# A change to a kernel

A Trainium2 kernel in raw Bass. Each change is traced through the code before it is run; then its result is given, and at the end why.

## The inputs

From the reference program:

~~~python
D_MODEL = 1024
BATCH = 1
SEQ = 512
DEPTH = 2
N_MIXERS = 2
N_LAYERS_A = (DEPTH + N_MIXERS - 1) // N_MIXERS
N_LAYERS_B = DEPTH // N_MIXERS
LRU_WIDTH = D_MODEL
LRU_HEADS = 4
LRU_HEAD_DIM = LRU_WIDTH // LRU_HEADS
CONV_WIDTH = 4
LRU_C = 8.0
MIN_RAD = 0.9
MAX_RAD = 0.999
POOL_WINDOWS = (2, 4, 8, 16)
POOL_GROUPS = len(POOL_WINDOWS)
POOL_GROUP_DIM = D_MODEL // POOL_GROUPS
D_FF = 4 * D_MODEL
N_MOD = 6
EPS = 1e-6
GRID_W = 64
HEAD_DIM = 64
NA_HEADS = 6
NA_WIN_H = 8
NA_WIN_W = 16
A_WIDTH = NA_HEADS * HEAD_DIM
MLA_HEADS = 6
MLA_Q_RANK = 256
MLA_KV_RANK = 128
MLA_NOPE = 64
MLA_ROPE = 32
MLA_QK = MLA_NOPE + MLA_ROPE
MLA_V = 64
B_WIDTH = MLA_HEADS * MLA_V
ROPE_THETA = 10000.0
Q_BLOCK = 128
CONV_GROUPS = 4
CONV_CH = CONV_GROUPS * HEAD_DIM
CONV_W = 3
C_WIDTH = CONV_CH
D_MIX = A_WIDTH + B_WIDTH + C_WIDTH
IN_SIZES = (A_WIDTH, A_WIDTH, A_WIDTH, MLA_Q_RANK, MLA_KV_RANK, MLA_ROPE, C_WIDTH, C_WIDTH, C_WIDTH)
IN_COLS = sum(IN_SIZES)
N_EXPERTS = 16
def setup_inputs(seed=0):
    out = dict(first_inputs(seed))
    for name, value in second_inputs(seed + 1).items():
        if name != "x":
            out[name + "_2"] = value
    return out
def setup_inputs(seed=0):
    import zlib
    import numpy as np
    out = dict(_drawn_inputs(seed))
    spreads = {}
    factors = {'lru_b_y': 3.88,
     'lru_b_in': 2.736,
     'lru_conv_b': 2.758,
     'lru_b_a': 8.0,
     'lru_b_x': 8.0,
     'lru_b_out': 3.597,
     'q_norm_a_2': 4.64,
     'k_norm_a_2': 5.401,
     'cq_norm_2': 4.184,
     'q_norm_b_2': 4.882,
     'k_norm_b_2': 4.885,
     'b_router_2': 5.633}
    for name, (base, spread) in spreads.items():
        noise = np.random.default_rng([zlib.crc32(name.encode()), seed]).standard_normal(out[name].shape)
        drawn = base * np.exp(spread * noise) if base else spread * noise
        out[name] = jnp.asarray(drawn.astype(out[name].dtype))
    for name, factor in factors.items():
        out[name] = (out[name] * factor).astype(out[name].dtype)
    return out
~~~

## The kernel

This version passes the check below. Parts that the changes do not touch are left out, as marked.

~~~python
from contextlib import ExitStack
import concourse.bass as bass
from concourse import mybir
F32 = mybir.dt.float32
U32 = mybir.dt.uint32
ACT = mybir.ActivationFunctionType
ALU = mybir.AluOpType
AX = mybir.AxisListType
P = 128
D = 1024
S = 512
KC = D // P
TC = S // P
FF = 4096
FC = FF // P
DEPTH = 2
EPS = 1e-6
WINDOWS = (2, 4, 8, 16)
PAD = 16
GRID = 64
NA_HEADS, HD = 6, 64
A_W = NA_HEADS * HD
RPB_H, RPB_W = 15, 31
TOEP = 2 * GRID - 1
B_HEADS, QK, NOPE, ROPE, VD = 6, 96, 64, 32, 64
QR, KVR = 256, 128
CONV = 256
EXPERTS, CAP, EFF = 16, 64, 1024
SLOT = 4096
GELU_C = 0.7978845608028654
VROWS = 35
DVE_LAYER = 173
ROW_A = dict(norm_mix_g=0, norm_ffn_g=16, lru_b_y=32, lru_b_in=40, lru_conv_w=48, lru_conv_b=80,
             lru_b_a=88, lru_b_x=96, lru_lambda=104, lru_b_out=112, pool_scale=120)
B_MOD, B_FINAL, B_C, B_ROWS = 0, 96, 104, 112
G_MIX, G_FFN, G_OUT, G_CQ, G_CKV, G_CONV, G_QA, G_KA = 0, 8, 16, 24, 26, 27, 33, 34
C_ID, C_FLIP, C_MASK, C_COS, C_SIN, C_INV, C_N = 0, 128, 256, 320, 384, 448, 512
class Chain:
    def __init__(self, eng, sem):
        self.eng, self.sem, self.n, self.loops = eng, sem, 0, []
    def value(self):
        v = self.n
        for reg, per in self.loops:
            v = reg * per + v
        return v
    def __call__(self, ins):
        self.n += 1
        ins.then_inc(self.sem, 1)
        self.eng.wait_ge(self.sem, self.value())
    def enter(self, reg, per):
        self.loops.append((reg, per))
        return self.n
    def leave(self, n0, count):
        reg, per = self.loops.pop()
        assert self.n - n0 == per, (self.n - n0, per)
        self.n = n0 + per * count
class Settle:
    def __init__(self, eng, sem):
        self.eng, self.sem = eng, sem
    def __call__(self):
        self.eng.sem_inc(self.sem, 1)
    def wait_ge(self, sem, value):
        self.eng.wait_ge(sem, value)
        if not isinstance(value, int):
            self()
def R1_IN(s, f):
    if s:
        return 16 * (f + 1)
    return 16 * (f + 1) + (112 if f >= 2 else 0) + (48 if f >= 7 else 0)
def one(ap):
    return ap.rearrange("p a n -> p (a n)")
def program(nc, a, out):
    with ExitStack() as ctx:
        def sb(name, shape, dt=F32):
            return ctx.enter_context(nc.sbuf_tensor(name, shape, dt))
        def sem(name):
            return ctx.enter_context(nc.semaphore(name))
        arena = sb("arena", [P, 50176])
        def at(lo, n, pat=None, **kw):
            v = arena[:, lo:lo + n]
            return v.rearrange(pat, **kw) if pat else v
        ps = ctx.enter_context(nc.psum_tensor("ps", [P, 8, 512], F32))
# ... lines 83 to 89 left out
        modc = sb("modc", [P, 96])
# ... lines 91 to 115 left out
        R = 32768
# ... lines 117 to 123 left out
        W = R + 11776
# ... lines 125 to 163 left out
        toep = nc.dram_tensor("toep", (DEPTH, NA_HEADS * RPB_H * TOEP), F32, kind="Internal").ap()
        xn_dram = nc.dram_tensor("xn_rows", (S, D), F32, kind="Internal").ap()
# ... lines 166 to 168 left out
        names = """const_in vecB_in vecA_in vec2_in x_in toep_zero rpb_in toep_out
          vec_T vec_cols xr_T x_done cond_t cond mod_sum mod_ps mod_cols
          sq_done ss_done inv_done rstd_done hn_part h_done
          lam lru_const
# ... lines 173 to 183 left out
        sm = {n: sem(n) for n in names}
# ... lines 185 to 192 left out
        F_FFN = ([3, 3, 3, 2], [8, 7, 7, 6])
        O_FFN = (0, 1)
        R1_FILLS = (12, 11, 11, 10)
        USES = [9, 9, 17, 17, 18, 18]
# ... lines 197 to 205 left out
            def fill(s, dst, src):
                if fills[s] >= 1:
                    sp.wait_ge(r1_used[s], fills[s])
                fills[s] += 1
                sp.dma_start(dst, src).then_inc(r1_in[s], 16)
            def k_rows(w, c0, c1, k0=0, k1=KC):
                return w.rearrange("(k p) n -> p k n", p=P)[:, k0:k1, c0:c1]
            def slot(s, k):
                return ring1[s].rearrange("p (k n) -> p k n", k=k)
# ... lines 215 to 231 left out
            def ffn(l):
                f0, o = F_FFN[l], O_FFN[l]
                settle()
                with sp.Fori(0, 2) as i:
                    for b in range(4):
                        s = (o + b) % 4
                        sp.wait_ge(r1_used[s], i + f0[s])
                        sp.dma_start(slot(s, KC), a["ffn_w1"][l].rearrange("(k p) n -> p k n", p=P)
                                     [:, :, bass.ds(i * 2048 + 512 * b, 512)]).then_inc(r1_in[s], 16)
                settle()
                with sp.Fori(0, 2) as i:
                    for b in range(4):
                        s = (o + b) % 4
                        sp.wait_ge(r1_used[s], i + (f0[s] + 2))
                        sp.dma_start(slot(s, FC), a["ffn_w2"][l].rearrange("(k p) n -> p k n", p=P)
                                     [:, :, bass.ds(i * 512 + P * b, P)]).then_inc(r1_in[s], 16)
# ... lines 248 to 273 left out
                def bias_tiles(h, i):
                    src = toep[bass.ds(l, 1), bass.ds(h * (RPB_H * TOEP), RPB_H * TOEP)]
                    for q in range(2):
                        view = bass.AP(src.tensor, src.offset + (1 - q) * TOEP, [[1, GRID], [1, 13 * TOEP + GRID]])
                        sp.dma_start(bias[i][q * GRID:(q + 1) * GRID].rearrange("p r n -> p (r n)")
                                     [:, 0:13 * TOEP + GRID], view).then_inc(bias_in[i], 16)
# ... lines 280 to 310 left out
                def half(e):
                    return e // 2 if isinstance(e, int) else pair_i
# ... lines 313 to 321 left out
        def _(act):
            settle = Settle(act, sm["settled"])
            def A(out, in_, *args, **kw):
                if settling:
                    settle()
                return nc.scalar.activation(out, in_, *args, **kw)
# ... lines 328 to 342 left out
            def second_vectors(l):
                o = l * VROWS
                for n, r, k in (("norm_mix_2", G_MIX, 8), ("norm_ffn_2", G_FFN, 8), ("out_norm_2", G_OUT, 8),
                                ("cq_norm_2", G_CQ, 2), ("ckv_norm_2", G_CKV, 1)):
                    act.dma_start(vrow[o + r:o + r + k, 2, :],
                                  a[n][l].rearrange("(r p) -> r p", p=P)).then_inc(sm["vec2_in"], 16)
                act.dma_start(vrow[o + G_CONV:o + G_CONV + 6, 2, :],
                              a["conv_w_2"][l].rearrange("w (r p) -> (w r) p", p=P)).then_inc(sm["vec2_in"], 16)
                for n, r in (("q_norm_a_2", G_QA), ("k_norm_a_2", G_KA)):
                    for i in range(2):
                        act.dma_start(vrow[o + r:o + r + 1, 2, HD * i:HD * i + HD],
                                      a[n][l:l + 1, :]).then_inc(sm["vec2_in"], 16)
# ... lines 355 to 362 left out
            def second_tables():
# ... lines 364 to 374 left out
                for l in range(DEPTH):
                    act.dma_start(toep[l].rearrange("(r c) -> r c", c=TOEP), toep_sb[0:90, l, 0:TOEP]).then_inc(sm["toep_out"], 16)
            def norm(u):
                for k in range(KC):
                    act.wait_ge(sm["x_done"], 8 * u + k + 1)
                    A(squares[u][:, k, :], xT[:, k, :], ACT.Square).then_inc(sm["sq_done"], 1)
                act.wait_ge(sm["inv_done"], u + 1)
                A(tmp[1], tmp[0], ACT.Sqrt).then_inc(sm["rstd_done"], 1)
                if u == 4:
                    return
                l, g, sh = u // 2, 5 + u, (0, 3)[u % 2]
                for k in range(KC):
                    act.wait_ge(sm["hn_part"], 8 * u + k + 1)
                    dst = hp[:, k, PAD:] if u == 2 else hT[:, k, :]
                    A(dst, hT[:, k, :], ACT.Identity, scale=small[:, g, k:k + 1],
                      bias=modc[:, l * 48 + sh * 8 + k:l * 48 + sh * 8 + k + 1]).then_inc(sm["h_done"], 1)
            norm(0)
            second_tables()
            settling.append(1)
# ... lines 394 to 405 left out
            def x_in(c, b):
                act.wait_ge(sm["xi_ps"], c + 1)
                A(one(xr[:, bass.ds(c, 1), 3:515]), ps[:, b, :], ACT.Identity,
                  bias=vA[:, bass.ds(c + 40, 1)]).then_inc(sm["xi_sb"], 1)
            def gates(c, j):
                t, n0 = tmp[2 + j], c * 3
                act.wait_ge(sm["gate_ps"], c + 1)
                A(t, ps[:, 2 + 2 * j, :], ACT.Tanh, scale=0.5, bias=small[:, 3, bass.ds(c, 1)]).then_inc(sm["gate_act"], 1)
                act.wait_ge(sm["gate_act"], n0 + 1)
                A(one(xr[:, bass.ds(c, 1), 0:512]), t, ACT.Tanh, scale=small[:, 10, bass.ds(c, 1)],
                  bias=small[:, 10, bass.ds(c, 1)]).then_inc(sm["gate_act"], 1)
                act.wait_ge(sm["gate_free"], c + 1)
                A(tmp[4 + j], ps[:, 3 + 2 * j, :], ACT.Tanh, scale=0.5, bias=small[:, 4, bass.ds(c, 1)]).then_inc(sm["gate_act"], 1)
# ... lines 419 to 435 left out
            def ffn(l):
                with act.Fori(0, 2) as i:
                    for b, j in ((b, j) for b in range(4) for j in range(4)):
                        c = i * 16 + (4 * b + j)
                        act.wait_ge(sm["f1_ps"], c + (l * 32 + 1))
                        if j == 3:
                            act.sem_inc(r1_used[(O_FFN[l] + b) % 4], 1)
                        act.wait_ge(sm["u_free"], c + (l * 32 + 3))
                        A(tmp[2 + j % 2], ps[:, j, :], ACT.Relu).then_inc(sm["relu_done"], 1)
            norm(1)
            ffn(0)
            norm(2)
            norm(3)
            ffn(1)
            norm(4)
            act.wait_ge(sm["toep_out"], 32)
            with act.Fori(0, DEPTH) as l:
# ... lines 453 to 456 left out
                def norm2(w):
                    for t in range(TC):
                        if w == 1:
                            act.wait_ge(sm["x_added"], l * 8 + (2 * t + 2))
                        A(xn[:, t, :], x_tok[:, t, :], ACT.Square, accum_out=st[:, t:t + 1]).then_inc(sm["n_ss"], 1)
                    act.wait_ge(sm["n_inv"], l * 2 + (w + 1))
                    A(st[:, 8:12], st[:, 4:8], ACT.Sqrt).then_inc(sm["n_rstd"], 1)
                    for k in range(KC):
                        act.wait_ge(sm["xt_ps"], l * 16 + (8 * w + k + 1))
                        A(hnT[:, k, :], ps[:, 4 + k % 2, :], ACT.Copy,
                          scale=gain[:, (G_MIX, G_FFN)[w] + k:(G_MIX, G_FFN)[w] + k + 1]).then_inc(sm["hn_ready"], 1)
# ... lines 468 to 473 left out
                def head_root(i):
                    act.wait_ge(sm["qk_ss"], l * 2 + (i + 1))
                    A(st[:, 48:96], st[:, 48:96], ACT.Sqrt).then_inc(sm["qk_r"], 1)
# ... lines 477 to 503 left out
                def stage(kind, p, dp, steps):
                    for i in steps:
                        act.wait_ge(sm["st_T"], l * 18 + p * (2, 4)[kind] + ((0, 6)[kind] + (2, 4)[kind] * dp + i + 1))
                        if kind == 0:
                            for rows, h in ((slice(0, P), 0),) if i == 0 else ((slice(0, HD), 0), (slice(HD, P), 1)):
                                ins = A((qT, kT)[i][rows, h, :], ps[rows, 4 + i, :], ACT.Copy,
                                        scale=gain[rows, G_QA + i:G_QA + i + 1])
                            ins.then_inc(sm["st_copied"], 1)
                        else:
                            A((qT, kT)[i // 2][0:QK, i % 2, :], ps[0:QK, 4 + i % 2, :], ACT.Copy).then_inc(sm["st_copied"], 1)
                    if steps[-1] == (1, 3)[kind]:
                        act.sem_inc(sm["stage_free"], 1)
# ... lines 516 to 534 left out
                    with act.Fori(0, 2) as p:
                        pair(kind, p, (kind, p, 1))
                    pair(kind, 2, (1, 0, 0) if kind == 0 else None)
                act.wait_ge(sm["m_ss"], l + 1)
                A(st[:, 16:24], st[:, 16:24], ACT.Sqrt).then_inc(sm["m_r"], 1)
                for c in range(6):
                    act.wait_ge(sm["mt_ps"], l * 6 + (c + 1))
                    A(hnT[:, c, :], ps[:, 4 + c % 2, :], ACT.Copy, scale=gain[:, G_OUT + c:G_OUT + c + 1]).then_inc(sm["mt_copied"], 1)
                norm2(1)
                act.dma_start(out_t, x_tok).then_inc(sm["acc_saved"], 16)
                act.wait_ge(sm["xn_done"], l * 8 + 8)
                act.dma_start(xn_dram.rearrange("(t p) d -> p t d", p=P), xn).then_inc(sm["xn_saved"], 16)
                act.wait_ge(sm["lg_max"], l + 1)
                A(lg.rearrange("p t e -> p (t e)"), lg.rearrange("p t e -> p (t e)"), ACT.Exp).then_inc(sm["lg_exp"], 1)
                with act.Fori(0, EXPERTS // 2) as i:
                    for b in range(2):
                        n = l * 16 + i * 2 + b
                        act.wait_ge(sm["g_ps"], n + 1)
                        if b == 0:
                            act.sem_inc(r2_used[1], 1)
                        A(hidt[b], ps[:, 2 * b, :], ACT.Tanh, scale=0.5).then_inc(sm["g_tanh"], 1)
                        act.wait_ge(sm["ht_ps"], n + 1)
                        A(hT2[b].rearrange("p k n -> p (k n)"), ps[:, 4, :], ACT.Copy).then_inc(sm["ht_copied"], 1)
                act.wait_ge(sm["put_free"], l * 16 + 18)
                act.dma_start(x_tok, out_t).then_inc(sm["x_ready"], 16)
            act.wait_ge(sm["x_ready"], 48)
        @block.vector
        def _(dve):
            V = nc.vector
            chain = Chain(dve, sm["dve_step"])
            settle = Settle(dve, sm["settled"])
            mul, add, sub = ALU.mult, ALU.add, ALU.subtract
            chain(V.memset(ones[:, :], 1.0))
            V.memset(toep_sb[:, :, :], 0.0).then_inc(sm["toep_zero"], 1)
            dve.wait_ge(sm["vec_T"], 1)
            V.tensor_copy(vB[:, :], ps[:, 5, 0:B_ROWS]).then_inc(sm["vec_cols"], 1)
            for k in range(KC):
                dve.wait_ge(sm["xr_T"], k + 1)
                V.tensor_copy(xT[:, k, :], ps[:, k % 4, :]).then_inc(sm["x_done"], 1)
            dve.wait_ge(sm["vec_cols"], 1)
            dve.wait_ge(sm["cond_t"], 1)
            cond = small[:, 5 + 8, :]
            chain(V.scalar_tensor_tensor(small[:, 14, :], small[:, 0, :], 1.0, vB[:, B_C:B_C + 8], add, mul))
            V.tensor_scalar(cond, small[:, 14, :], 0.5, None, mul).then_inc(sm["cond"], 1)
            dve.wait_ge(sm["cond"], 1)
            dve.wait_ge(sm["vec_T"], 2)
            V.tensor_copy(vA[:, :], ps[:, 4, 0:P]).then_inc(sm["vec_cols"], 1)
            dve.wait_ge(sm["vec_cols"], 2)
            dve.wait_ge(sm["lam"], 2)
            e, z, z2, q = small[:, 2, :], small[:, 11, :], small[:, 12, :], small[:, 14, :]
            chain(V.tensor_scalar(z, e, 2.0, None, add))
            chain(V.reciprocal(z, z))
            chain(V.tensor_tensor(z, z, e, mul))
            chain(V.tensor_tensor(z2, z, z, mul))
            chain(V.tensor_scalar(q, z2, 1.0 / 15, None, mul))
            for n in (13, 11, 9, 7, 5, 3):
                chain(V.scalar_tensor_tensor(q, q, 1.0 / n, z2, add, mul))
            chain(V.scalar_tensor_tensor(q, q, 1.0, z, add, mul))
            chain(V.tensor_scalar(z2, vA[:, 104:112], -1.0, 0.0, mul, ALU.max))
            chain(V.scalar_tensor_tensor(z, q, 2.0, z2, mul, add))
            V.tensor_scalar(small[:, 10, :], z, -2.0, None, mul).then_inc(sm["lru_const"], 1)
            for j in range(2):
                for half in range(2):
                    dve.wait_ge(r1_in[2 * j + half], 16)
                    w = ring1[2 * j + half].rearrange("p (k n) -> p k n", k=4)
                    for kk in range(4):
                        k = 4 * half + kk
                        if k == 0:
                            ins = V.tensor_scalar(acc0[j], w[:, kk, :], cond[:, 0:1], None, mul)
                        else:
                            ins = V.scalar_tensor_tensor(acc0[j], w[:, kk, :], cond[:, k:k + 1], acc0[j], mul, add)
                        if kk == 3:
                            ins.then_inc(r1_used[2 * j + half], 1)
                            dve.wait_ge(r1_used[2 * j + half], 1)
                        else:
                            chain(ins)
            def mod_columns(n):
                l, j = divmod(n, 6)
                dve.wait_ge(sm["mod_ps"], n + 1)
                V.tensor_tensor(modc[:, 8 * n:8 * n + 8], ps[:, 7, 8 * n:8 * n + 8], vB[:, 8 * n:8 * n + 8], add) \
                    .then_inc(sm["mod_cols"], 1)
                if j in (1, 4):
                    dve.wait_ge(sm["mod_cols"], n + 1)
                    u = 2 * l + (j == 4)
                    g = (0, 16)[j == 4] + 8 * l
                    V.scalar_tensor_tensor(small[:, 5 + u, :], modc[:, 8 * n:8 * n + 8], 1.0, vA[:, g:g + 8], add, mul) \
                        .then_inc(sm["gain_done"], 1)
            def mean_square(u):
                dve.wait_ge(sm["ss_done"], u + 1)
                chain(V.tensor_scalar(tmp[0], ps[:, 6, :], 1.0 / D, EPS, mul, add))
                V.reciprocal(tmp[0], tmp[0]).then_inc(sm["inv_done"], 1)
            def norm(u):
                if u >= 1:
                    mean_square(u)
                dve.wait_ge(sm["rstd_done"], u + 1)
                for k in range(KC):
                    if u < 4:
                        V.tensor_tensor(hT[:, k, :], xT[:, k, :], tmp[1], mul).then_inc(sm["hn_part"], 1)
                    else:
                        V.scalar_tensor_tensor(hT[:, k, :], xT[:, k, :], vB[:, B_FINAL + k:B_FINAL + k + 1],
                                               tmp[1], mul, mul).then_inc(sm["fin_done"], 1)
            mean_square(0)
            mod_columns(0)
            mod_columns(1)
            dve.wait_ge(sm["gain_done"], 1)
            V.memset(xr[:, :, 0:3], 0.0)
            norm(0)
            with dve.Fori(0, 2) as i:
                n0 = chain.enter(i, 4)
                for b in range(4):
                    c, t = i * 4 + b, tmp[2 + b % 2]
                    g = one(gelu_b[:, bass.ds(c, 1), :])
                    dve.wait_ge(sm["y_sq"], c + 1)
                    chain(V.tensor_scalar(t, t, 0.044715, 1.0, mul, add))
                    V.tensor_tensor(t, t, g, mul).then_inc(sm["y_arg"], 1)
                    dve.wait_ge(sm["y_tanh"], c + 1)
                    V.scalar_tensor_tensor(g, t, 1.0, g, add, mul)
                chain.leave(n0, 2)
            mod_columns(2)
            dve.wait_ge(sm["vec_T"], 3)
            V.tensor_copy(v2[:, :], ps[:, 4, 0:DEPTH * VROWS]).then_inc(sm["vec_cols"], 1)
            def conv(c):
                dve.wait_ge(sm["xi_sb"], c + 1)
                o = one(xc[:, bass.ds(c, 1), :])
                chain(V.tensor_scalar(o, one(xr[:, bass.ds(c, 1), 0:512]), vA[:, bass.ds(c + 48, 1)],
                                      vA[:, bass.ds(c + 80, 1)], mul, add))
                for w in range(1, 4):
                    ins = V.scalar_tensor_tensor(o, one(xr[:, bass.ds(c, 1), w:w + 512]), vA[:, bass.ds(c + (48 + 8 * w), 1)],
                                                 o, mul, add)
                    if w < 3:
                        chain(ins)
                    else:
                        ins.then_inc(sm["conv_done"], 1)
            def recur(h, j):
                c = h * 2 + j
                T = one(xr[:, bass.ds(c, 1), 0:512])
                v = one(gate_v[:, bass.ds(c, 1), :])
                dve.wait_ge(sm["gate_ps"], h * 2 + 2)
                dve.wait_ge(sm["gate_act"], c * 3 + 3)
                V.scalar_tensor_tensor(v, tmp[4 + j], 1.0, one(xc[:, bass.ds(c, 1), :]), add, mul) \
                    .then_inc(sm["gate_free"], 1)
                dve.wait_ge(sm["gate_free"], c + 3)
                chain(V.tensor_scalar(tmp[0], T, -1.0, 1.0, mul, add))
                chain(V.reciprocal(tmp[0], tmp[0]))
                V.tensor_tensor(v, v, tmp[0], mul)
                chain(V.scalar_tensor_tensor(one(xc[:, bass.ds(c, 1), :]), T, 1.0, tmp[0], add, mul))
                V.tensor_scalar(T, T, -1.0, 1e-30, mul, ALU.max).then_inc(sm["neg_done"], 1)
            conv(0)
            conv(1)
            with dve.Fori(0, 2) as h:
                n0 = chain.enter(h, 12)
                conv(h * 2 + 2)
                conv(h * 2 + 3)
                dve.wait_ge(sm["conv_done"], h * 2 + 4)
                recur(h, 0)
                recur(h, 1)
                chain.leave(n0, 2)
            mod_columns(3)
            conv(6)
            conv(7)
            dve.wait_ge(sm["conv_done"], 8)
            for h in (2, 3):
                recur(h, 0)
                recur(h, 1)
            mod_columns(4)
            with dve.Fori(0, KC) as c:
                n0 = chain.enter(c, 2)
                h, v = one(xr[:, bass.ds(c, 1), 0:512]), one(gate_v[:, bass.ds(c, 1), :])
                dve.wait_ge(sm["sqrt_done"], c + 1)
                chain(V.tensor_tensor(v, v, h, mul))
                chain(V.tensor_tensor_scan(h, one(xc[:, bass.ds(c, 1), :]), v, 0.0, mul, add))
                V.scalar_tensor_tensor(one(hT[:, bass.ds(c, 1), :]), h, 0.5, one(gelu_b[:, bass.ds(c, 1), :]), mul, mul).then_inc(sm["z_done"], 1)
                chain.leave(n0, KC)
            for c in range(KC):
                dve.wait_ge(sm["wo_ps"], c + 1)
                t = tmp[2 + c % 2]
                chain(V.tensor_scalar(t, ps[:, c % 4, :], vA[:, 112 + c:113 + c], modc[:, 16 + c:17 + c], add, mul))
                V.tensor_tensor(xT[:, c, :], xT[:, c, :], t, add).then_inc(sm["x_done"], 1)
            for s in (1, 2):
                dve.sem_inc(r1_used[s], 1)
            def ffn(l):
                with dve.Fori(0, 8) as i:
                    for j in range(4):
                        c = i * 4 + j
                        dve.wait_ge(sm["relu_done"], c + (32 * l + 1))
                        V.tensor_tensor(one(u2[:, bass.ds(c, 1), :]), tmp[2 + j % 2], ps[:, j, :], mul).then_inc(sm["u_free"], 1)
                if l == 0:
                    mod_columns(6)
                    mod_columns(7)
                    mod_columns(8)
                with dve.Fori(0, 2) as i:
                    for b in range(4):
                        c = i * 4 + b
                        x = one(xT[:, bass.ds(c, 1), :])
                        dve.wait_ge(sm["f2_ps"], c + (8 * l + 1))
                        dve.sem_inc(r1_used[(O_FFN[l] + b) % 4], 1)
                        V.scalar_tensor_tensor(x, ps[:, b, :], modc[:, bass.ds(c + (48 * l + 40), 1)], x, mul, add) \
                            .then_inc(sm["x_done"], 1)
            mod_columns(5)
            norm(1)
            ffn(0)
            mod_columns(9)
            mod_columns(10)
            chain(V.tensor_tensor(small[:, 9, :], modc[:, 64:72], vA[:, 120:128], mul))
            V.memset(hp[:, :, 0:PAD], 0.0)
            for i in range(2):
                V.memset(pw[i][:, :, 0:PAD], 0.0)
            norm(2)
            for g, win in enumerate(WINDOWS):
                dve.wait_ge(sm["h_done"], 16 + 2 * g + 2)
                if g >= 1:
                    dve.wait_ge(sm["pool_done"], g)
                src = x0 = hp[:, 2 * g:2 * g + 2, :]
                w, n = 1, 0
                while w < win:
                    dst = pw[n % 2]
                    chain(V.tensor_tensor(dst[:, :, PAD:], src[:, :, PAD:], src[:, :, PAD - w:PAD + S - w], add))
                    src, w, n = dst, 2 * w, n + 1
                inv = const[:, C_INV + 16 * g:C_INV + 16 * g + 16].unsqueeze(1).to_broadcast([P, 2, 16])
                V.scalar_tensor_tensor(hT[:, 2 * g:2 * g + 2, 16:], src[:, :, PAD + 16:], 1.0 / win,
                                       x0[:, :, PAD + 16:], mul, sub)
                chain(V.tensor_tensor(src[:, :, PAD:PAD + 16], src[:, :, PAD:PAD + 16], inv, mul))
                V.tensor_tensor(hT[:, 2 * g:2 * g + 2, 0:16], src[:, :, PAD:PAD + 16], x0[:, :, PAD:PAD + 16], sub) \
                    .then_inc(sm["pool_done"], 1)
            for c in range(KC):
                dve.wait_ge(sm["wp_ps"], c + 1)
                V.scalar_tensor_tensor(xT[:, c, :], ps[:, c % 4, :], small[:, 9, c:c + 1], xT[:, c, :], mul, add) \
                    .then_inc(sm["x_done"], 1)
            dve.sem_inc(r1_used[0], 1)
            mod_columns(11)
            norm(3)
            ffn(1)
            norm(4)
            for t in range(TC):
                for half in range(2):
                    n = 2 * t + half
                    dve.wait_ge(sm["fin_T"], n + 1)
                    ins = V.tensor_copy(x_tok[:, t, 512 * half:512 * half + 512], ps[:, n % 4, :])
                    ins.then_inc(sm["fin_copied"], 1)
            dve.wait_ge(sm["fin_copied"], 8)
            chain(V.memset(st[:, 156:157], 0.0))
            V.tensor_copy(st[:, 157:158], st[:, 156:157]).then_inc(sm["x_ready"], 16)
            with dve.Fori(0, DEPTH) as l:
                c0 = chain.enter(l, DVE_LAYER)
                gain = st[:, 96:96 + VROWS]
                def norm2(w):
                    dve.wait_ge(sm["n_ss"], l * 8 + (4 * w + 4))
                    chain(V.tensor_scalar(st[:, 4:8], st[:, 0:4], 1.0 / D, EPS, mul, add))
                    V.reciprocal(st[:, 4:8], st[:, 4:8]).then_inc(sm["n_inv"], 1)
                    dve.wait_ge(sm["n_rstd"], l * 2 + (w + 1))
                    for t in range(TC):
                        V.tensor_scalar(xn[:, t, :], x_tok[:, t, :], st[:, 8 + t:9 + t], None, mul).then_inc(sm["xn_done"], 1)
                norm2(0)
                dve.wait_ge(sm["proj_copied"], l * 16 + 16)
                chain(V.tensor_tensor(p3sq, p3[:, :, 0:384], p3[:, :, 0:384], mul))
                V.tensor_reduce(st[:, 16:20], p3sq[:, :, 0:QR], AX.X, add)
                chain(V.tensor_reduce(st[:, 20:24], p3sq[:, :, QR:], AX.X, add))
                V.tensor_scalar(st[:, 16:20], st[:, 16:20], 1.0 / QR, EPS, mul, add)
                chain(V.tensor_scalar(st[:, 20:24], st[:, 20:24], 1.0 / KVR, EPS, mul, add))
                V.reciprocal(st[:, 16:24], st[:, 16:24]).then_inc(sm["c_ss"], 1)
                dve.wait_ge(sm["c_r"], l + 1)
                for t in range(TC):
                    V.tensor_scalar(p3[:, t, 0:QR], p3[:, t, 0:QR], st[:, 24 + t:25 + t], None, mul)
                    V.tensor_scalar(p3[:, t, QR:384], p3[:, t, QR:384], st[:, 28 + t:29 + t], None, mul).then_inc(sm["c_normed"], 1)
                for h in range(B_HEADS):
                    ins = V.tensor_copy(kb[:, :, h, NOPE:], p3[:, :, 384:416])
                ins.then_inc(sm["kr_copied"], 1)
                qa12 = qk.rearrange("p t (h d) -> p (t h) d", d=HD)
                chain(V.tensor_tensor(normsq, qk.rearrange("p t d -> p (t d)"), qk.rearrange("p t d -> p (t d)"), mul))
                chain(V.tensor_reduce(st[:, 48:96], normsq.rearrange("p (h d) -> p h d", d=HD), AX.X, add))
                chain(V.tensor_scalar(st[:, 48:96], st[:, 48:96], 1.0 / HD, EPS, mul, add))
                V.reciprocal(st[:, 48:96], st[:, 48:96]).then_inc(sm["qk_ss"], 1)
                dve.wait_ge(sm["qk_r"], l * 2 + 1)
                chain(V.tensor_tensor(qa12, qa12, st[:, 48:96].unsqueeze(2).to_broadcast([P, 48, HD]), mul))
                dve.wait_ge(sm["p2_copied"], l * 16 + 16)
                sq = normsq[:, 0:2304]
                for i, x in enumerate((qb, kb)):
                    flat = x.rearrange("p t h d -> p (t h d)")
                    chain(V.tensor_tensor(sq, flat, flat, mul))
                    chain(V.tensor_reduce(st[:, 48 + 24 * i:72 + 24 * i], sq.rearrange("p (h d) -> p h d", d=QK), AX.X, add))
                chain(V.tensor_scalar(st[:, 48:96], st[:, 48:96], 1.0 / QK, EPS, mul, add))
                V.reciprocal(st[:, 48:96], st[:, 48:96]).then_inc(sm["qk_ss"], 1)
                dve.wait_ge(sm["qk_r"], l * 2 + 2)
                for i, x in enumerate((qb, kb)):
                    v = x.rearrange("p t h d -> p (t h) d")
                    chain(V.tensor_tensor(v, v, st[:, 48 + 24 * i:72 + 24 * i].unsqueeze(2).to_broadcast([P, 24, QK]), mul))
                    g = qkg[:, i, bass.ds(l, 1), :].to_broadcast([P, 24, QK])
                    chain(V.tensor_tensor(v, v, g, mul))
                    x1, x2 = x[:, :, :, NOPE:NOPE + 16], x[:, :, :, NOPE + 16:]
                    cos = const[:, C_COS:C_COS + 64].rearrange("p (t n) -> p t n", t=TC).unsqueeze(2).to_broadcast([P, TC, B_HEADS, 16])
                    sin = const[:, C_SIN:C_SIN + 64].rearrange("p (t n) -> p t n", t=TC).unsqueeze(2).to_broadcast([P, TC, B_HEADS, 16])
                    V.tensor_tensor(ropet[0], x1, cos, mul)
                    V.tensor_tensor(ropet[1], x2, sin, mul)
                    V.tensor_tensor(ropet[2], x2, cos, mul)
                    chain(V.tensor_tensor(ropet[3], x1, sin, mul))
                    V.tensor_tensor(x1, ropet[0], ropet[1], sub)
                    ins = V.tensor_tensor(x2, ropet[2], ropet[3], add)
                    if i == 0:
                        chain(ins)
                    else:
                        ins.then_inc(sm["qk_normed"], 1)
                V.memset(cu[:, :, 0:1], 0.0)
                V.memset(cu[:, :, 513:514], 0.0)
                for j in range(2):
                    dve.wait_ge(sm["conv_copied"], l * 6 + (3 * j + 3))
                    chain(V.tensor_tensor(cu[:, j, 1:513], cv[:, 4 + j, :], cv[:, j, :], mul))
                    w = [gain[:, G_CONV + 2 * k + j:G_CONV + 2 * k + j + 1] for k in range(3)]
                    chain(V.tensor_scalar(oc[:, j, :], cu[:, j, 0:512], w[0], None, mul))
                    chain(V.scalar_tensor_tensor(oc[:, j, :], cu[:, j, 1:513], w[1], oc[:, j, :], mul, add))
                    chain(V.scalar_tensor_tensor(oc[:, j, :], cu[:, j, 2:514], w[2], oc[:, j, :], mul, add))
                    chain(V.tensor_tensor(oc[:, j, :], oc[:, j, :], cv[:, 2 + j, :], mul))
                    V.tensor_tensor(cvs[:, j, :], oc[:, j, :], oc[:, j, :], mul).then_inc(sm["conv_sq"], 1)
                dve.wait_ge(sm["conv_sq"], l * 2 + 2)
                V.memset(kT[HD:P, 0, :], 0.0)
                V.memset(kT[0:HD, 1, :], 0.0).then_inc(sm["conv_out"], 1)
                dve.wait_ge(sm["cs_ps"], l + 1)
                chain(V.tensor_scalar(cvs[:, 0, :], ps[:, 6, :], 1.0 / CONV, EPS, mul, add))
                V.reciprocal(cvs[:, 0, :], cvs[:, 0, :]).then_inc(sm["c_inv"], 1)
                dve.wait_ge(sm["c_rstd"], l + 1)
                V.scalar_tensor_tensor(oc[:, 0, :], oc[:, 0, :], gain[:, G_OUT + 6:G_OUT + 7], cvs[:, 1, :], mul, mul)
                chain(V.scalar_tensor_tensor(oc[:, 1, :], oc[:, 1, :], gain[:, G_OUT + 7:G_OUT + 8], cvs[:, 1, :], mul, mul))
                def heads(kind):
# ... lines 857 to 860 left out
                        def out_tile(i):
                            hh, t = divmod(i, 4)
                            dve.wait_ge(sm["o_ps"], n + (i + 1))
                            if kind == 0:
                                dst = one(qk[:, t:t + 1, bass.ds(p * 128 + 64 * hh, 64)])
                            else:
                                dst = one(qb[:, t, bass.ds(p * 2 + hh, 1), 0:VD])
                            V.tensor_scalar(dst, ps[:, 6 + i % 2, 0:64], st[:, 144 + i:145 + i], None, mul) \
                                .then_inc(sm["o_done"], 1)
# ... lines 870 to 980 left out
        def _(pe):
# ... lines 982 to 994 left out
            tr(ps[:, 4, 0:P], vrow[:, 0, :], ident).then_inc(sm["vec_T"], 1)
            def mod_sum(n):
                src = acc0[n] if n < 2 else mod_acc[n % 2]
                if n >= 1:
                    pe.wait_ge(sm["mod_cols"], n)
                if n < 2:
                    pe.wait_ge(r1_used[2 * n + 1], 1)
                else:
                    pe.wait_ge(sm["mod_sum"], n - 1)
                for k in range(KC):
                    ins = mm(ps[:, 7, 8 * n + k:8 * n + k + 1], src[:, P * k:P * k + P], ones[:, 0:1], start=True, stop=True)
                ins.then_inc(sm["mod_ps"], 1)
            def norm(u):
                for k in range(KC):
                    pe.wait_ge(sm["sq_done"], 8 * u + k + 1)
                    ins = mm(ps[:, 6, :], ones[:, :], squares[u][:, k, :], start=(k == 0), stop=(k == KC - 1))
                ins.then_inc(sm["ss_done"], 1)
            def dense(name, slots, fill, u, freed, base=0):
                if u is None:
                    pe.wait_ge(r1_in[slots[0]], 16 * (fill + 1))
                    w = ring1[slots[0]].rearrange("p (k n) -> p k n", k=KC)
                    for k in range(KC):
                        pe.wait_ge(sm["z_done"], k + 1)
                        for c in range(4):
                            ins = mm(ps[:, c, :], w[:, k, P * c:P * c + P], hT[:, k, :], start=(k == 0), stop=(k == KC - 1))
                            if k == KC - 1:
                                ins.then_inc(sm[name], 1)
                for c in range(4 if u is None else 0, KC):
                    s = slots[c // 4]
                    if c % 4 == 0:
                        pe.wait_ge(r1_in[s], 16 * (fill + 1))
                    if c >= 4:
                        pe.wait_ge(sm[freed], base + c - 3)
                    w = ring1[s].rearrange("p (k n) -> p k n", k=KC)
                    for k in range(KC):
                        if c == 0:
                            pe.wait_ge(sm["h_done"], 8 * u + k + 1)
                        ins = mm(ps[:, c % 4, :], w[:, k, P * (c % 4):P * (c % 4) + P], hT[:, k, :],
                                 start=(k == 0), stop=(k == KC - 1))
                    ins.then_inc(sm[name], 1)
            norm(0)
            mod_sum(0)
            mod_sum(1)
            dense("y_ps", (0, 1), 1, 0, "y_sb")
            mod_sum(2)
            n = DEPTH * VROWS
            pe.wait_ge(sm["vec2_in"], 16 * DEPTH * 10)
            tr(ps[:, 4, 0:n], vrow[0:n, 2, :], ident[0:n, 0:n]).then_inc(sm["vec_T"], 1)
            pe.wait_ge(sm["y_sb"], 8)
            pe.wait_ge(sm["vec_cols"], 3)
            def x_in(c):
                s = 2 + c // 4
                if c % 4 == 0:
                    pe.wait_ge(r1_in[s], 32)
                if c >= 2:
                    pe.wait_ge(sm["xi_sb"], c - 1)
                w = ring1[s].rearrange("p (k n) -> p k n", k=KC)
                for k in range(KC):
                    ins = mm(ps[:, c % 2, :], w[:, k, P * (c % 4):P * (c % 4) + P], hT[:, k, :],
                             start=(k == 0), stop=(k == KC - 1))
                ins.then_inc(sm["xi_ps"], 1)
            wg = ring1[0].rearrange("p (g h i n) -> p g h i n", g=2, h=4, i=2)
            def gates(c):
                h, j = divmod(c, 2)
                if c == 0:
                    pe.wait_ge(r1_in[0], R1_IN(0, 2))
                pe.wait_ge(sm["conv_done"], 2 * h + 2)
                if c >= 2:
                    pe.wait_ge(sm["gate_act"], 3 * (c - 1))
                for g in range(2):
                    for i in range(2):
                        ins = mm(ps[:, 2 + 2 * (c % 2) + g, :], wg[:, g, h, i, P * j:P * j + P], xc[:, 2 * h + i, :],
                                 start=(i == 0), stop=(i == 1))
                ins.then_inc(sm["gate_ps"], 1)
            x_in(0)
            x_in(1)
            for h in range(4):
                for j in range(2):
                    if h < 3:
                        x_in(2 * h + 2 + j)
                for j in range(2):
                    gates(2 * h + j)
                if h == 1:
                    mod_sum(3)
            mod_sum(4)
            pe.wait_ge(sm["gate_act"], 24)
            dense("wo_ps", (1, 2), 2, None, "x_done", 8)
            def ffn(l):
                f0, o = F_FFN[l], O_FFN[l]
                def first(i):
                    for b in range(4):
                        s = (o + b) % 4
                        pe.wait_ge(r1_in[s], i * 16 + R1_IN(s, f0[s]))
                        w = ring1[s].rearrange("p (k n) -> p k n", k=KC)
                        for j in range(4):
                            pe.wait_ge(sm["u_free"], i * 16 + (32 * l + 4 * b + j + 1))
                            for k in range(KC):
                                if b == 0 and j == 0:
                                    pe.wait_ge(sm["h_done"], 8 * (2 * l + 1) + k + 1)
                                ins = mm(ps[:, j, :], w[:, k, P * j:P * j + P], hT[:, k, :], start=(k == 0), stop=(k == KC - 1))
                            ins.then_inc(sm["f1_ps"], 1)
                if l == 0:
                    first(0)
                    mod_sum(6)
                    first(1)
                    mod_sum(7)
                    mod_sum(8)
                else:
                    with pe.Fori(0, 2) as i:
                        first(i)
                pe.wait_ge(sm["u_free"], 32 * l + 36)
                with pe.Fori(0, 2) as i:
                    for b in range(4):
                        s = (o + b) % 4
                        pe.wait_ge(r1_in[s], i * 16 + R1_IN(s, f0[s] + 2))
                        pe.wait_ge(sm["x_done"], i * 4 + (16 + 16 * l + b - 3))
                        w = ring1[s].rearrange("p (k n) -> p k n", k=FC)
                        for f in range(FC):
                            ins = mm(ps[:, b, :], w[:, f, :], u2[:, f, :], start=(f == 0), stop=(f == FC - 1))
                        ins.then_inc(sm["f2_ps"], 1)
            mod_sum(5)
            norm(1)
            ffn(0)
            mod_sum(9)
            mod_sum(10)
            norm(2)
            pe.wait_ge(r1_in[0], R1_IN(0, 7))
            wp = ring1[0][:, 0:2048].rearrange("p (g i n) -> p g i n", g=4, i=2)
            for c in range(KC):
                g, j = divmod(c, 2)
                pe.wait_ge(sm["pool_done"], g + 1)
                if c >= 4:
                    pe.wait_ge(sm["x_done"], 24 + c - 3)
                for i in range(2):
                    ins = mm(ps[:, c % 4, :], wp[:, g, i, P * j:P * j + P], hT[:, 2 * g + i, :], start=(i == 0), stop=(i == 1))
                ins.then_inc(sm["wp_ps"], 1)
            mod_sum(11)
            norm(3)
            ffn(1)
            norm(4)
            for t in range(TC):
                for half in range(2):
                    n = 2 * t + half
                    if n >= 4:
                        pe.wait_ge(sm["fin_copied"], n - 3)
                    for k in range(4):
                        pe.wait_ge(sm["fin_done"], 4 * half + k + 1)
                        ins = tr(ps[:, n % 4, P * k:P * k + P], hT[:, 4 * half + k, P * t:P * t + P], ident)
                    ins.then_inc(sm["fin_T"], 1)
            pe.wait_ge(sm["gains_in"], 16 * 8)
            with pe.Fori(0, DEPTH) as l:
                def norm2(w):
                    pe.wait_ge(sm["xn_done"], l * 8 + (4 * w + 4))
                    for k in range(KC + w):
                        if k >= 2:
                            pe.wait_ge(sm["hn_ready"], l * 16 + (8 * w + k - 1))
                        if k < KC:
                            for t in range(TC):
                                ins = tr(ps[:, 4 + k % 2, P * t:P * t + P], xn[:, t, P * k:P * k + P], ident)
                            ins.then_inc(sm["xt_ps"], 1)
                        if w == 1 and k >= 1:
                            pe.wait_ge(sm["hn_ready"], l * 16 + (8 + k))
                            ins = mm(ps[0:EXPERTS, 6, :], wr_l[:, k - 1, :], hnT[:, k - 1, :], start=(k == 1), stop=(k == KC))
                    if w == 1:
                        ins.then_inc(sm["lg_ps"], 1)
                def landed(s, n):
                    pe.wait_ge(r2_in[s], l * R2_IN[s] + 16 * n)
                def used(s, name, value):
                    pe.wait_ge(sm[name], value)
                    pe.sem_inc(r2_used[s], 1)
                norm2(0)
                pe.wait_ge(sm["hn_ready"], l * 16 + 8)
                for j in range(4):
                    n = 384 if j < 3 else 416
                    landed(j, 2 if j < 3 else 1)
                    w = ring2[j][:, 0:KC * n].rearrange("p (k n) -> p k n", k=KC)
                    for t in range(TC):
                        if j >= 1:
                            pe.wait_ge(sm["proj_copied"], l * 16 + (4 * j + t - 3))
                        for k in range(KC):
                            ins = mm(ps[:, t, 0:n], hnT[:, k, P * t:P * t + P], w[:, k, :], start=(k == 0), stop=(k == KC - 1))
                        ins.then_inc(sm["proj_ps"], 1)
                pe.wait_ge(sm["c_normed"], l * 4 + 4)
                for i in range(3):
                    for t in range(TC):
                        ins = tr(ps[:, 4 + i, P * t:P * t + P], p3[:, t, P * i:P * i + P], ident)
                    ins.then_inc(sm["ct_ps"], 1)
                pe.wait_ge(sm["ct_copied"], l * 3 + 3)
                for t in range(TC):
                    for i in range(4):
                        if t == 0:
                            pe.wait_ge(sm["proj_copied"], l * 16 + (13 + i))
                        else:
                            pe.wait_ge(sm["p2_copied"], l * 16 + (4 * t + i - 3))
                        if i < 2:
                            for k in range(2):
                                ins = mm(ps[:, i, 0:288], cT[:, k, P * t:P * t + P], ring2[1 + k][:, 3072 + 288 * i:3360 + 288 * i],
                                         start=(k == 0), stop=(k == 1))
                        else:
                            ins = mm(ps[:, i, 0:384], cT[:, 2, P * t:P * t + P], ring2[0][:, 3072 + 384 * (i - 2):3456 + 384 * (i - 2)],
                                     start=True, stop=True)
                        ins.then_inc(sm["p2_ps"], 1)
                for c in range(6):
                    s, j = divmod((0, 4, 2, 1, 5, 3)[c], 3)
                    s += 4
                    if c < 2:
                        landed(s, 1)
                    if c >= 4:
                        pe.wait_ge(sm["conv_copied"], l * 6 + (c - 3))
                    w = ring2[s][:, 0:3072].rearrange("p (k n) -> p k n", k=KC)
                    for k in range(KC):
                        ins = mm(ps[:, 4 + c % 4, :], w[:, k, P * j:P * j + P], hnT[:, k, :], start=(k == 0), stop=(k == KC - 1))
                    ins.then_inc(sm["conv_ps"], 1)
                pe.wait_ge(sm["conv_sq"], l * 2 + 2)
                for s, name, value in ((0, "p2_ps", l * 16 + 16), (1, "p2_ps", l * 16 + 16),
                                       (2, "p2_ps", l * 16 + 16), (4, "conv_ps", l * 6 + 6), (5, "conv_ps", l * 6 + 6)):
                    used(s, name, value)
                for j in range(2):
                    ins = mm(ps[:, 6, :], ones[:, :], cvs[:, j, :], start=(j == 0), stop=(j == 1))
                ins.then_inc(sm["cs_ps"], 1)
                def stage(kind, p, dp, steps):
                    m = l * 18 + p * (2, 4)[kind] + (0, 6)[kind] + (2, 4)[kind] * dp
                    for i in steps:
                        if i == 0:
                            pe.wait_ge(sm["staged"], l * 12 + p * 2 + (6 * kind + 2 * dp + 2))
                        if i >= 2:
                            pe.wait_ge(sm["st_copied"], m + (i - 1))
                        for t in range(TC):
                            if kind == 0:
# ... lines 1224 to 1233 left out
                    def scores(i):
                        hh, t = divmod(i, 4)
                        if kind == 0:
                            q, k = qT[:, 0], kT[:, hh]
                        else:
                            q, k = (x[0:QK, hh] for x in (qT, kT))
                        mm(ps[:, i % 2, :], q[:, P * t:P * t + P], k, start=True, stop=True).then_inc(sm["s_ps"], 1)
# ... lines 1241 to 1317 left out
                        def halves(bank, lhs, s, first, last):
                            if s < 2 or s >= 6:
                                r2 = l * R2_IN[s] + i * 16 + R2_BASE[s]
                            else:
                                r2 = l * R2_IN[s] + i * 32 + (16 * b + R2_BASE[s])
                            pe.wait_ge(r2_in[s], r2)
                            wv = ring2[s].rearrange("p (k n) -> p k n", k=4)
                            for k in range(4):
                                for half in range(2):
                                    ins = mm(ps[CAP * half:CAP * half + CAP, bank, :], lhs(k), wv[:, k, 512 * half:512 * half + 512],
                                             start=(first and k == 0), stop=(last and k == 3))
                            return ins
# ... lines 1330 to 1346 left out
        def _(pool):
            G = nc.gpsimd
# ... lines 1349 to 1353 left out
            def mod_blocks(l, j0, pairs, done):
                with pool.Fori(0, pairs) as i:
                    n0 = chain.enter(i, 28)
                    for b in range(2):
                        n = 6 * l + j0 + b
                        col = i * (2 * D) + (j0 + b) * D
                        def load(k):
                            pool.dma_start(mod_in[k % 2], a["w_mod"][l][P * k:P * k + P, bass.ds(col, D)]) \
                                .then_inc(mod_in_s[k % 2], 16)
# ... lines 1363 to 1365 left out
                        for k in range(KC):
# ... lines 1367 to 1373 left out
                            if k > 0:
# ... lines 1375 to 1377 left out
                                else:
                                    ins.then_inc(sm["mod_sum"], 1)
                    chain.leave(n0, pairs)
            mod_blocks(0, 2, 2, 0)
# ... lines 1382 to 1402 left out
                def gather(e, b, k):
                    G.tensor_copy(get_c[b][:, :], get_i[0:CAP, e:e + 1] if isinstance(e, int) else get_i[0:CAP, bass.ds(e, 1)]) \
                        .then_inc(sm["get_col"], 1)
                    waits.wait_ge(sm["get_col"], k)
                    G.indirect_dma_start(out=xg[b][0:CAP], out_offset=None, in_=xn_dram,
                                         in_offset=bass.IndirectOffsetOnAxis(ap=get_c[b][:, 0:1], axis=0)).then_inc(got[b], 16)
                def scatter(e, b):
                    n = l * 16 + e
                    G.tensor_copy(put_c[b][:, :], put_i[:, e:e + 1] if isinstance(e, int) else put_i[:, bass.ds(e, 1)]) \
                        .then_inc(sm["put_col"], 1)
                    waits.wait_ge(sm["put_col"], n + 1)
                    waits.wait_ge(sm["ye_done"], n + 1)
                    G.indirect_dma_start(out=out_rows, out_offset=bass.IndirectOffsetOnAxis(ap=put_c[b][:, 0:1], axis=0),
                                         in_=ye[b], in_offset=None, compute_op=add).then_inc(put[b], 16)
                def scattered(e, b):
                    waits.wait_ge(put[b], l * 128 + 16 + (e - b) * 8)
                    pool.sem_inc(sm["put_free"], 1)
# ... lines 1420 to 1449 left out
_INS = ["x", "c", "w_mod", "b_mod", "norm_mix_g", "norm_ffn_g", "lru_w_y", "lru_b_y", "lru_w_in", "lru_b_in",
# ... lines 1451 to 1455 left out
def kernel(**inputs):
# ... lines 1457 to 1461 left out
    for name in _INS:
        arr = np.ascontiguousarray(inputs[name])
        arrays[f"in_{name}"] = arr
        aps[name] = nc.dram_tensor(f"in_{name}", arr.shape, mybir.dt.from_np(arr.dtype), kind="ExternalInput").ap()
    arrays["consts"] = constants()
    aps["consts"] = nc.dram_tensor("consts", (P, C_N), F32, kind="ExternalInput").ap()
    out = nc.dram_tensor("out", (1, S, D), F32, kind="ExternalOutput").ap()
# ... lines 1469 to 1472 left out
~~~

## The check

Each version is built for the chip and then run in the instruction-level simulator with its race detector on. The run must end, and the outputs must be finite and agree with the reference within bounds. A version can fail by a data race, a semaphore race, a deadlock, NaN or inf, wrong values, a read of memory that it has not written, or a refusal by the build. The simulator fills memory that was never written with NaN and refuses most reads of bytes that still belong to an earlier tile. The race detector takes semaphore waits and drains, with what follows from them, as order. Queue order serves between TensorE's matmuls and transposes, except in the row-tile case below; on another engine it does not order a compute instruction's write after an earlier compute instruction's read, whatever the distance. It also counts as data races, when nothing orders them, two engines on one PSUM bank and 32-partition quadrant, reads included; two matmuls from different row tiles of one tiling mode into one bank and quadrant; and two Pool instructions in which different Q7 cores both read or both write the same 16 partitions, the cores being counted from each operand's start partition. A wait on an engine's compute instruction covers its earlier compute instructions. Most reads of SBUF or PSUM bytes last written under another tensor's name are refused, padding included.

## Change 1, to the kernel above

~~~diff
--- before.py
+++ after.py
@@ -624,7 +624,7 @@
                 chain(V.tensor_scalar(tmp[0], ps[:, 6, :], 1.0 / D, EPS, mul, add))
                 V.reciprocal(tmp[0], tmp[0]).then_inc(sm["inv_done"], 1)
             def norm(u):
-                if u >= 1:
+                if u not in (0, 2):
                     mean_square(u)
                 dve.wait_ge(sm["rstd_done"], u + 1)
                 for k in range(KC):
@@ -722,6 +722,9 @@
                     mod_columns(6)
                     mod_columns(7)
                     mod_columns(8)
+                else:
+                    mod_columns(11)
+                    dve.wait_ge(sm["mod_cols"], 12)
                 with dve.Fori(0, 2) as i:
                     for b in range(4):
                         c = i * 4 + b
@@ -733,13 +736,14 @@
             mod_columns(5)
             norm(1)
             ffn(0)
-            mod_columns(9)
-            mod_columns(10)
+            mean_square(2)
             chain(V.tensor_tensor(small[:, 9, :], modc[:, 64:72], vA[:, 120:128], mul))
             V.memset(hp[:, :, 0:PAD], 0.0)
             for i in range(2):
                 V.memset(pw[i][:, :, 0:PAD], 0.0)
             norm(2)
+            mod_columns(9)
+            mod_columns(10)
             for g, win in enumerate(WINDOWS):
                 dve.wait_ge(sm["h_done"], 16 + 2 * g + 2)
                 if g >= 1:
@@ -761,7 +765,6 @@
                 V.scalar_tensor_tensor(xT[:, c, :], ps[:, c % 4, :], small[:, 9, c:c + 1], xT[:, c, :], mul, add) \
                     .then_inc(sm["x_done"], 1)
             dve.sem_inc(r1_used[0], 1)
-            mod_columns(11)
             norm(3)
             ffn(1)
             norm(4)
@@ -1102,6 +1105,7 @@
                 else:
                     with pe.Fori(0, 2) as i:
                         first(i)
+                    mod_sum(11)
                 pe.wait_ge(sm["u_free"], 32 * l + 36)
                 with pe.Fori(0, 2) as i:
                     for b in range(4):
@@ -1115,9 +1119,9 @@
             mod_sum(5)
             norm(1)
             ffn(0)
+            norm(2)
             mod_sum(9)
             mod_sum(10)
-            norm(2)
             pe.wait_ge(r1_in[0], R1_IN(0, 7))
             wp = ring1[0][:, 0:2048].rearrange("p (g i n) -> p g i n", g=4, i=2)
             for c in range(KC):
@@ -1128,7 +1132,6 @@
                 for i in range(2):
                     ins = mm(ps[:, c % 4, :], wp[:, g, i, P * j:P * j + P], hT[:, 2 * g + i, :], start=(i == 0), stop=(i == 1))
                 ins.then_inc(sm["wp_ps"], 1)
-            mod_sum(11)
             norm(3)
             ffn(1)
             norm(4)
~~~

### Trace

1. The hunks in order.
- DVE `norm`: skips `mean_square` for u = 0 and 2 (ps bank 6, tmp[0], `inv_done`).
- DVE `ffn`, l = 1: adds `mod_columns(11)` and a wait for mod_cols 12 (bank 7 columns 88..95, modc[:, 88:96]).
- DVE after ffn(0): `mean_square(2)` replaces `mod_columns(9)` and `(10)`, which move behind norm(2) (modc[:, 72:88], small[:, 8]).
- DVE before norm(3): `mod_columns(11)` is removed.
- PE `ffn`, l = 1: adds `mod_sum(11)` after the first loop.
- PE: norm(2) now precedes `mod_sum(9)` and `(10)`; the old `mod_sum(11)` is removed.

2. Is every mean still formed exactly once? norm(0) keeps the explicit `mean_square(0)`, norm(2) gets the explicit one, and u = 1, 3, 4 call it inside. inv_done therefore reaches 1..5 in order, matching ACT's `inv_done, u + 1`. The number of chain calls is unchanged, and none moved into or out of a Fori.

3. Does PE's norm(2) overwrite bank 6 too early? It waits for sq_done 17, from ACT, which waited for x_done 17. That increment is in DVE's ffn(0), after mean_square(1) read the bank. The overwrite is ordered.

4. The multiply into small[:, 9] reads modc[:, 64:72], written by mod_columns(8). The old `mod_columns(10)` supplied `dve.wait_ge(sm["mod_cols"], n + 1)`, a wait on DVE's own completions, and that wait has moved away. Is the read now bare? `mean_square(2)` begins with a chained tensor_scalar whose completion is waited for before the multiply is issued. It lies behind mod_columns(8) on DVE, so the write is covered. The Trainium skill's VectorE page says a same-engine read after write is unsafe without a semaphore; here one stands between.

5. The memsets of the hp and pw pads used to precede the chain in mean_square(2). Now nothing chained follows them before the pool loop, whose reads at PAD - w touch the pads. Two paths order them. DVE waits for h_done 18; ACT's instruction k = 1 waited for hn_part 18, on a DVE instruction behind the memsets. Also, mod_columns(10) waits for mod_cols 11, again behind them. ACT writes hp only from PAD on, disjoint from the pad.

6. What does ACT read in norm(2)? The bias is modc[:, 48:56] (n = 6) and the scale is small[:, 7] (n = 7, u = 2). Both are made in DVE's ffn(0), and hn_part 17 covers them. mod_columns(9) and (10) may run beside ACT, but write modc[:, 72:88] and small[:, 8]: other bytes. For norm(3) ACT needs modc[:, 72:80] and small[:, 8]; hn_part 25 comes after both writers.

7. The handshake around norm(2), by values:
- PE norm(2) gives ss_done 3; DVE gives inv_done 3, ACT rstd_done 3, DVE hn_part 17..24.
- PE mod_sum(9) needs mod_cols 9, which mod_columns(8) gave, and Pool's mod_sum 8; it gives mod_ps 10.
- DVE mod_columns(9) takes mod_ps 10 and gives mod_cols 10.
- PE mod_sum(10) needs mod_cols 10 and gives mod_ps 11; mod_columns(10) takes it and gives mod_cols 11.
- PE then waits for pool_done 1, and DVE enters the pool loop.

No wait points backwards. Bank 7 alternates between PE and DVE under mod_cols and mod_ps, so the two never meet there.

8. mod 11. Its only printed consumer is `modc[:, bass.ds(c + (48 * l + 40), 1)]` with l = 1: columns 88 (c = 0), 92 (c = 4), 95 (c = 7). All are read in the second Fori, behind the new wait for mod_cols 12. PE issues all f1 work (f1_ps 64), then mod_sum(11), needing mod_cols 11 (already given) and Pool's mod_sum 10. DVE finishes its u loop, giving u_free up to 64 increments of its own plus those from unseen lines, and takes mod_ps 12. PE's following wait for u_free 68 depends on that u loop alone, as it did for mod 5's layer. There is no cycle. Banks 0..3 are not touched by mod_sum.

9. Could the later read of mod_acc[1] meet a reuse of those bytes? In ffn(0) mod_sum(6..8) already read mod_acc beside ring1, u2, hT and tmp, so ffn(1)'s own buffers are not shared with it. Pool's reuse condition and the gate of the first ring2 loads are left out; mod_blocks cannot be settled from here. This remains a small residual risk.

10. Does norm(3) lose an order with mod_columns(11) gone? xT and hT are still guarded by mean_square(3)'s chain and by rstd_done 4; modc[:, 88:96] is not read there.

11. Forecast: a pass. The riskiest new access is the multiply reading modc[:, 64:72] without mod_columns(10)'s wait, closed by `chain(V.tensor_scalar(tmp[0], ps[:, 6, :], ...))` in mean_square(2). The pads come next, closed by the h_done wait. The remaining doubt is the unseen reuse of mod_acc, which would show as a data race.

Verdict before the run: it passes the check (chance of passing: 88 in 100).

### Result

The version passed the check.

## Why change 1 passed

A near version failed with a data race:

~~~text
RaceCondition: Single-core race (core 0)
READ(modc) without proper synchronization with prior op WRITE(modc) which is DVE instruction #353, but this READ is only synchronized with DVE instructions through #352.
Prior Instruction I-2821 : DVE TensorTensor wait:S[mod_ps]>=12 out=[dt.float32@modc_set+88:[[96, 128], [1, 8]]] in=[dt.float32@ps_set+3672:[[4096, 128], [1, 8]], dt.float32@vB_set+88:[[112, 128], [1, 8]]] op=AluOpType.add  update:S[mod_cols]++1
[cut]
~~~

From that version to this one:

~~~diff
--- before.py
+++ after.py
@@ -725,4 +725,5 @@
                 else:
                     mod_columns(11)
+                    dve.wait_ge(sm["mod_cols"], 12)
                 with dve.Fori(0, 2) as i:
                     for b in range(4):
~~~

The place most easily broken is modc[:, 88:96]. `mod_columns(11)` has j = 5, so it carries no wait on `mod_cols` of its own, and the second Fori of `ffn(1)` reads those columns at once through `modc[:, bass.ds(c + (48 * l + 40), 1)]`. The line `dve.wait_ge(sm["mod_cols"], 12)` makes DVE wait for that write to complete.

The near version lacks only this line. Its message names the prior write: TensorTensor on modc+88, waiting for mod_ps 12 and incrementing mod_cols, DVE instruction #353. The READ was synchronized only through #352. That is likely the last product of the u loop, whose `u_free` PE waited for before giving `f2_ps`; the reader is not named, likely the c = 0 update. In the starting kernel the chain in `mean_square(3)` stood between write and read. The rule, from the message and the Trainium skill's VectorE page, is that DVE program order does not make a read after write safe.

The other read that lost its old wait, modc[:, 64:72], is kept right by the chained `tensor_scalar` in `mean_square(2)`. The hp and pw pads are covered by `h_done`, reached through later DVE increments. The bank 7 handshake keeps its order of mod_cols and mod_ps values.

On a chip. No chip run of this version is shown, and a pass in the simulator leaves that open.

The trace in hindsight. The forecast was right. Step 8 decided it: it put the reads of columns 88, 92 and 95 behind the new wait for mod_cols 12, the very line that the near version lacks. Step 4 did the same for modc[:, 64:72]; its chained instruction completes after `mod_columns(8)`. Recounted, ACT's sq_done 17 and hn_part 18, mod_ps 10 and 11, and u_free 68 all hold. Steps 8 and 9 rested partly on left-out lines: the increments of u_free beyond the 64 of `ffn`, and Pool's reuse of mod_acc with the first ring2 loads. The pass settles both for the simulator, as it does the order of the pads in step 5.

To carry over. When a block that writes a tile on VectorE is moved next to its reader, look for a wait that covers that write's completion; a cross-engine wait reaching only the instruction before it is not enough.
